# A change to a kernel

A Trainium2 kernel in raw Bass. Each change is traced through the code before it is run; then its result is given, and at the end why.

## The inputs

From the reference program:

~~~python
D_MODEL = 1024
BATCH = 1
SEQ = 256
DEPTH = 1
DEC_BATCH = 1
DEC_SEQ = 1024
PAST_LEN = 512
GRID_W = 64
D_CONV = 512
CONV_WIDTH = 31
N_HEADS_NA = 8
HEAD_DIM = 64
D_ATTN = N_HEADS_NA * HEAD_DIM
NA_ROWS_MAX = 8
NA_COLS = 16
N_EXPERTS = 16
D_EXPERT = 2048
EC_CAPACITY = 2
N_MOD = 6
EPS = 1e-6
D_IN = 2 * D_CONV + 3 * D_ATTN + 2 * D_MODEL
kernel_name = "hybrid_conformer_natten_ec_diffusion_step"
_drawn_inputs = setup_inputs
def setup_inputs(seed: int = 0) -> dict:
    key = jax.random.key(seed)
    ks = jax.random.split(key, 24)
    def nrm(k, shape, scale):
        return jax.random.normal(k, shape, jnp.float32) * scale
    L = DEPTH
    return {
        'x_prompt': nrm(ks[0], (BATCH, SEQ, D_MODEL), 1.0),
        'x_sample': nrm(ks[1], (DEC_BATCH, DEC_SEQ, D_MODEL), 1.0),
        'cache_ctx_k': nrm(ks[2], (DEC_BATCH, L, PAST_LEN, N_HEADS_NA, HEAD_DIM), 1.0),
        'cache_ctx_v': nrm(ks[3], (DEC_BATCH, L, PAST_LEN, N_HEADS_NA, HEAD_DIM), 1.0),
        'c': nrm(ks[4], (DEC_BATCH, D_MODEL), 1.0),
        'c_ctx': nrm(ks[5], (D_MODEL,), 1.0),
        'w_ada': nrm(ks[6], (L, D_MODEL, N_MOD * D_MODEL), 0.5 * D_MODEL ** -0.5),
        'b_ada': nrm(ks[7], (L, N_MOD * D_MODEL), 0.02),
        'norm1_g': 1.0 + nrm(ks[8], (L, D_MODEL), 0.02),
        'w_in': nrm(ks[9], (L, D_MODEL, D_IN), D_MODEL ** -0.5),
        'conv_dw_w': nrm(ks[10], (L, CONV_WIDTH, D_CONV), CONV_WIDTH ** -0.5),
        'conv_dw_b': nrm(ks[11], (L, D_CONV), 0.02),
        'conv_ln_g': 1.0 + nrm(ks[12], (L, D_CONV), 0.02),
        'conv_ln_b': nrm(ks[13], (L, D_CONV), 0.02),
        'w_conv_pw': nrm(ks[14], (L, D_CONV, D_MODEL), D_CONV ** -0.5),
        'na_rpb': nrm(ks[15], (L, N_HEADS_NA, 2 * NA_ROWS_MAX - 1, 2 * NA_COLS - 1), 0.1),
        'w_attn_o': nrm(ks[16], (L, D_ATTN, D_MODEL), D_ATTN ** -0.5),
        'w_out': nrm(ks[17], (L, D_MODEL, D_MODEL), D_MODEL ** -0.5),
        'norm2_g': 1.0 + nrm(ks[18], (L, D_MODEL), 0.02),
        'w_router': nrm(ks[19], (L, D_MODEL, N_EXPERTS), D_MODEL ** -0.5),
        'w_gate_e': nrm(ks[20], (L, N_EXPERTS, D_MODEL, D_EXPERT), D_MODEL ** -0.5),
        'w_up_e': nrm(ks[21], (L, N_EXPERTS, D_MODEL, D_EXPERT), D_MODEL ** -0.5),
        'w_down_e': nrm(ks[22], (L, N_EXPERTS, D_EXPERT, D_MODEL), D_EXPERT ** -0.5),
        'final_g': 1.0 + nrm(ks[23], (D_MODEL,), 0.02),
    }
def setup_inputs(seed=0):
    import zlib
    import numpy as np
    out = dict(_drawn_inputs(seed))
    spreads = {}
    factors = {'cache_ctx_k': 6.553,
     'cache_ctx_v': 5.582,
     'norm1_g': 3.104,
     'conv_dw_b': 8.0,
     'conv_ln_g': 8.0,
     'conv_ln_b': 8.0,
     'na_rpb': 174.183,
     'norm2_g': 7.209,
     'final_g': 23.729}
    for name, (base, spread) in spreads.items():
        noise = np.random.default_rng([zlib.crc32(name.encode()), seed]).standard_normal(out[name].shape)
        drawn = base * np.exp(spread * noise) if base else spread * noise
        out[name] = __import__('jax').numpy.asarray(drawn.astype(out[name].dtype))
    for name, factor in factors.items():
        out[name] = (out[name] * factor).astype(out[name].dtype)
    return out
~~~

## The kernel

This version passes the check below. Parts that the changes do not touch are left out, as marked.

~~~python
from contextlib import ExitStack
import numpy as np
import concourse.bass as bass
from concourse import mybir
ALU = mybir.AluOpType
ACT = mybir.ActivationFunctionType
F32 = mybir.dt.float32
F32R = mybir.dt.float32r
U32 = mybir.dt.uint32
AX_X = mybir.AxisListType.X
ds = bass.ds
P = 128
D = 1024
KD = D // P
TS, TP = 1024, 256
T = TS + TP
NT = T // P
GRID_W = 64
ROWS = TS // GRID_W
PAST = 512
DC = 512
KC = DC // P
TAPS = 31
PAD = TAPS // 2
DH = 64
HEADS = 8
# ... lines 27 to 32 left out
MASKED = -1e30
RPB_R, RPB_C = 15, 31
SLOTS = 14
# ... lines 36 to 40 left out
PAIRS = []
# ... lines 42 to 45 left out
def window_masks():
# ... lines 47 to 49 left out
    col = np.where((kc >= start) & (kc < start + 16), 0.0, MASKED).astype(np.float32)
# ... lines 51 to 54 left out
def backbone(nc, A, O):
    ctx = ExitStack()
    with ctx:
        def sem(name):
            return ctx.enter_context(nc.semaphore(name))
        arena_at = -(-nc.sbuf_base // 32) * 32
        arena = ctx.enter_context(nc.sbuf_tensor("arena", [P, 53120], F32))
        def at(off, *dims):
            n = int(np.prod(dims))
            v = arena[:, off:off + n]
            if len(dims) == 1:
                return v
            names = "abcd"[:len(dims)]
            return v.rearrange(f"p ({' '.join(names)}) -> p {' '.join(names)}",
                               **{k: d for k, d in zip(names, dims)})
        def rounded_at(name, off, *dims):
            v = nc.alloc_sbuf_tensor_at(name, [P, int(np.prod(dims))], F32R, offset=arena_at + 4 * off)
            return v[:, :].rearrange("p (a b) -> p a b", a=dims[0])
# ... lines 73 to 79 stand in the diff
        hT = at(HT, KD, T)
        conv = at(CONV, KC, CONV_W)
        glu = at(GLU, KC, GLU_W)
        qT = at(Q, KC, T)
        kT = at(K, KC, T)
        vtok = at(V, NT, DC)
        xin = at(K, NT, D)
        ws = [at(R + 2048 * i, KD, 256) for i in range(4)]
        sg = at(R + 8192, 2, 512)
        sq = [at(R + 7168, KC, 512), at(R + 2048, KC, 512)]
        rs = at(GLU + 2944, T)
        bias = [[(at(GLU + 2944 * i + 1472 * h, SLOTS, GRID_W), at(GLU + 2944 * i + 1472 * h + 896, 9, GRID_W))
# ... lines 92 to 101 stand in the diff
        wm = [at(R + 3072 * i, 24, P) for i in range(2)]
        w_up = [rounded_at(f"w_up{i}", R + 6144 + 2048 * i, 16, P) for i in range(2)]
        w_down = [rounded_at(f"w_down{i}", R + 3072 * i, 16, P) for i in range(2)]
# ... lines 105 to 144 left out
        C = R + 10240
        def const(*dims):
            nonlocal C
            v = at(C, *dims)
            C += int(np.prod(dims))
            return v
        ident, ones = const(P), const(P)
# ... lines 152 to 156 left out
        dw = const(KC, TAPS)
        wr = const(KD, NE)
        ss, std, rstd = const(NT), const(NT), const(NT)
        eps = const(1)
# ... lines 161 to 175 stand in the diff
        modrow = at(C + P + DC, 2, 256)
        braw = at(C, 2, SLOTS, GRID_W)
        mask = at(C + 2 * SLOTS * GRID_W, 10, GRID_W)
        gs = [at(GLU + 4096, 2, 512), at(C, 2, 512)]
# ... lines 180 to 193 left out
        rpbp = nc.dram_tensor("rpbp", (RP + NR + RP,), F32, kind="Internal")
        rpbp_ap = rpbp.ap()
        w_in = A["w_in"][0].rearrange("(k p) n -> p k n", p=P)
        w_ada = A["w_ada"][0].rearrange("(k p) n -> p k n", p=P)
# ... lines 198 to 207 left out
        ws_in = [sem(f"ws_in{i}") for i in range(4)]
        wm_in = [sem(f"wm_in{i}") for i in range(2)]
        slot_in = [sem(f"slot_in{i}") for i in range(6)]
        bias_in, b14_ok = sem("bias_in"), sem("b14_ok")
# ... lines 212 to 220 left out
        pads, u_ready, sg_ok, u_free, qk_free = (sem(n) for n in ("pads", "u_ready", "sg_ok", "u_free", "qk_free"))
        v_ready, v_done = sem("v_ready"), sem("v_done")
        chain = sem("chain")
        conv_done = sem("conv_done")
# ... lines 225 to 232 stand in the diff
        wh_ok, wl_ok, hh_ok, hl_ok = sem("wh_ok"), sem("wl_ok"), sem("hh_ok"), sem("hl_ok")
# ... lines 234 to 239 left out
        xhat_out, state_out, y_out = sem("xhat_out"), sem("state_out"), sem("y_out")
# ... lines 241 to 245 left out
        ht_ready, hhi_ok, hlo_ok = sem("ht_ready"), sem("hhi_ok"), sem("hlo_ok")
# ... lines 247 to 303 stand in the diff
        @block.sync
        def _(sp):
            def vec(name, row):
                n = int(np.prod(A[name].shape)) // P
                flat = A[name]
                while len(flat.shape) > 1:
                    flat = flat[0]
                sp.dma_start(rows[row:row + n, :], flat.rearrange("(k p) -> k p", p=P)).then_inc(rows_in, 16)
            for name, key in (("c", "c"), ("c_ctx", "ctx"), ("norm1_g", "n1"), ("norm2_g", "n2"), ("b_ada", "bada"),
                              ("conv_dw_b", "dwb"), ("conv_ln_g", "lng"), ("conv_ln_b", "lnb")):
                vec(name, CV[key])
            sp.dma_start(dwr[0:TAPS, :], A["conv_dw_w"][0]).then_inc(dwr_in, 16)
# ... lines 316 to 329 stand in the diff
            sp.dma_start(rpbp_ap[RP + NR:].rearrange("(a b) -> a b", a=1), eps_zero[0:1, 0:RP]).then_inc(rpb_done, 16)
            sp.dma_start(rpbp_ap[RP:RP + NR].rearrange("(a b) -> a b", a=HEADS),
                         A["na_rpb"][0].rearrange("h r c -> h (r c)")).then_inc(rpb_done, 16)
            for j in range(8):
# ... lines 334 to 336 left out
                n0 = 2 * DC * (j // 4) + P * (j % 4)
                ws_load(j % 2, w_in, n0, n0 + DC)
# ... lines 339 to 345 stand in the diff
            sp.wait_ge(dw_ok, 1)
            sp.wait_ge(colv_ok, 1)
            sp.dma_start(mask, A["window_masks"]).then_inc(mask_in, 16)
            def load_bias(hp):
                for h in range(2):
                    for half in range(2):
                        off = RP + (1 - half) * RPB_C + 15 - (GRID_W - 1)
                        src = bass.AP(rpbp, off + (2 * hp + h) * RPB_R * RPB_C,
                                      [[1, GRID_W], [RPB_C, SLOTS], [1, GRID_W]])
                        sp.dma_start(braw[64 * half:64 * half + 64, h, :, :], src).then_inc(bias_in, 16)
# ... lines 356 to 360 left out
            sp.dma_start(O["state_k"][0, 0].rearrange("(t p) h d -> p t (h d)", p=P), kst).then_inc(state_out, 16)
            sp.wait_ge(v_done, 20)
            sp.dma_start(O["state_v"][0, 0].rearrange("(t p) h d -> p t (h d)", p=P), vtok[:, 8:10, :]).then_inc(state_out, 16)
            sp.wait_ge(ln_var, 2)
            sp.dma_start(vc, A["cache_ctx_v"][0, 0].rearrange("(t p) h d -> p t (h d)", p=P)).then_inc(vc_in, 16)
# ... lines 366 to 380 stand in the diff
                with sp.Fori(0, 3) as i:
# ... lines 382 to 445 left out
        def _(pool):
            nc.gpsimd.memset(ident, 0.0).then_inc(idents, 1)
# ... lines 448 to 451 left out
            nc.gpsimd.affine_select(out=ident, in_=ident, compare_op=ALU.not_equal, fill=1.0, base=0,
                                    pattern=[[-1, P]], channel_multiplier=1).then_inc(idents, 1)
# ... lines 454 to 492 stand in the diff
                    nc.gpsimd.indirect_dma_start(
                        out=xg[0:cap, i, :], out_offset=None, in_=xhat,
                        in_offset=bass.IndirectOffsetOnAxis(ap=gidx[0:cap, i:i + 1].bitcast(U32), axis=0)).then_inc(gathered, 16)
            def scatter(e):
                pool.wait_ge(ye_ok, e * 3 + 3)
                pool.wait_ge(sidx_ok, e + 1)
                pool.sem_inc(pool_turn, 1)
                nc.gpsimd.indirect_dma_start(
                    out=yacc, out_offset=bass.IndirectOffsetOnAxis(ap=sidx[:, 0:1].bitcast(U32), axis=0),
                    in_=ye, in_offset=None, compute_op=ALU.add).then_inc(scattered, 16)
                nc.gpsimd.indirect_dma_start(
                    out=yacc.rearrange("t (n c) -> (t n) c", n=4),
                    out_offset=bass.IndirectOffsetOnAxis(ap=sidx[:, 1:2].bitcast(U32), axis=0),
                    in_=yep, in_offset=None, compute_op=ALU.add).then_inc(scattered, 16)
# ... lines 507 to 514 left out
        def _(pe):
            def mm(out, lhsT, rhs, start, stop):
                return nc.tensor.matmul(out, lhsT, rhs, start=start, stop=stop)
            def tr(out, in_, n):
                return nc.tensor.transpose(out, in_, ident[0:n, 0:n])
# ... lines 520 to 600 left out
            for tc, (t0, n) in enumerate(TOK):
# ... lines 602 to 605 left out
                if tc < 2:
                    for h in (2 * tc, 2 * tc + 1):
                        if h < 2:
                            pe.wait_ge(ks_done, h + 1)
                        else:
                            pe.wait_ge(kc_done, h - 1)
                        for t in range(PAST // P):
                            last = tr(bank[6 + h % 2][:, P * t:P * t + P], kraw[:, t, P * h:P * h + P], P)
                        last.then_inc(kc_ready, 1)
            pe.wait_ge(kc_done, 4)
# ... lines 616 to 681 stand in the diff
                        pe.wait_ge(wm_in[s], i * 64 + (256 * tc + 64))
                        pe.wait_ge(m_free, i * 2 + (8 * tc + s + 1))
                        for which, k0, src, c0 in ((2, 16, conv, CONV_AT[tc]), (3, 20, qT, t0)):
# ... lines 685 to 855 left out
        def _(act):
# ... lines 857 to 936 left out
            for t in range(2):
                act.wait_ge(ks_ready, t + 1)
                A_(kst[:, t, :], bank[6 + t][:, :], ACT.Copy).then_inc(ks_done, 1)
# ... lines 940 to 948 left out
            for tc, (t0, n) in enumerate(TOK):
                c0 = CONV_AT[tc]
                for k in range(KC):
                    act.wait_ge(ln_norm, 4 * tc + k + 1)
                    last = A_(conv[:, k, c0:c0 + n], conv[:, k, c0:c0 + n], ACT.Silu, scale=colv[:, CV["lng"] + k:CV["lng"] + k + 1],
# ... lines 954 to 1002 stand in the diff
            def sigmoids(s, n, before):
                act.wait_ge(m_ready, before + 1)
# ... lines 1005 to 1012 stand in the diff
                    A_(h_up[q][:, :, 0:n], hT[:, 2 * q:2 * q + 2, t0:t0 + n], ACT.Copy).then_inc(hh_ok, 1)
# ... lines 1014 to 1082 left out
            def xe_leave(e, c0, c1):
                for c in range(c0, c1):
                    act.wait_ge(tin_ready, e * 16 + 8)
                    A_(xeT[:, c, :], bank[c // 4][:, P * (c % 4):P * (c % 4) + P], ACT.Identity,
                       bias=sh2[:, c, 0:1], scale=A2[:, c, 0:1]).then_inc(xe_act, 1)
# ... lines 1088 to 1149 left out
        def _(dve):
            V_ = nc.vector
            steps = [0]
# ... lines 1153 to 1218 left out
            base = steps[0]
# ... lines 1220 to 1231 left out
            for tc, (t0, n) in enumerate(TOK):
                c0 = CONV_AT[tc]
                dve.wait_ge(ln_sum, tc + 1)
                for k in range(KC):
                    V_.scalar_tensor_tensor(out=conv[:, k, c0:c0 + n], in0=bank[2 * tc][:, 0:n], scalar=-1.0 / DC,
                                            in1=conv[:, k, c0:c0 + n], op0=ALU.mult, op1=ALU.add).then_inc(ln_mid, 1)
            for tc, (t0, n) in enumerate(TOK):
# ... lines 1239 to 1242 left out
                link(V_.reciprocal(rs[:, t0:t0 + n], rs[:, t0:t0 + n]))
                for k in range(KC):
                    V_.tensor_tensor(conv[:, k, c0:c0 + n], conv[:, k, c0:c0 + n], rs[:, t0:t0 + n], ALU.mult).then_inc(ln_norm, 1)
            dve.wait_ge(ada_copied, 26)
# ... lines 1247 to 1313 stand in the diff
            def gated(s, t0, n, c, before):
# ... lines 1315 to 1317 left out
                last.then_inc(m_free, 1)
                dve.wait_ge(m_free, before + 3)
                V_.tensor_tensor(merged[:, ds(c, 1), t0:t0 + n].rearrange("p a n -> p (a n)"),
                                 gs[s][:, 0, 0:n], gs[s][:, 1, 0:n], ALU.add).then_inc(m_done, 1)
# ... lines 1322 to 1418 left out
            src = [affT[0:GP, 0:TS // 2], work[0:GP, :]]
# ... lines 1420 to 1548 left out
~~~

## The check

Each version is built for the chip and then run in the instruction-level simulator with its race detector on. The run must end, and the outputs must be finite and agree with the reference within bounds. A version can fail by a data race, a semaphore race, a deadlock, NaN or inf, wrong values, a read of memory that it has not written, or a refusal by the build. The simulator fills memory that was never written with NaN and refuses most reads of bytes that still belong to an earlier tile.

## Change 1, to the kernel above

~~~diff
--- before.py
+++ after.py
@@ -73,7 +73,8 @@
         def plain_at(name, off, *dims):
             v = nc.alloc_sbuf_tensor_at(name, [P, int(np.prod(dims))], F32, offset=arena_at + 4 * off)
             return v[:, :].rearrange("p (a b) -> p a b", a=dims[0])
-        bank = [ctx.enter_context(nc.psum_tensor(f"bank{i}", [P, 512], F32)) for i in range(8)]
+        psum = ctx.enter_context(nc.psum_tensor("bank", [P, 8 * 512], F32))
+        bank = [psum[:, 512 * i:512 * i + 512] for i in range(8)]
         HT, CONV, GLU = 0, 10240, 15480
         Q, K, V = 21400, 26520, 31640
         R = 36760
@@ -92,10 +93,8 @@
                  for h in range(2)] for i in range(2)]
         kcT = at(R, KC, PAST)
         vc = at(R + 2048, PAST // P, DC)
-        S = at(R + 4096, 2, 576)
-        Pr = at(R + 5248, 2, 1088)
-        PT = at(R + 7424, 2, 1152)
-        qz = at(R + 9728, 4, P)
+        PT = at(R + 4096, 2, 9 * P)
+        Ploc = [[at(R + 6400 + 1152 * i + 576 * h, 576) for h in range(2)] for i in range(2)]
         kraw = at(R + 4096, PAST // P, DC)
         kst = at(R + 6144, 2, DC)
         merged = at(K, KD, T)
@@ -161,15 +160,16 @@
         small = const(3, 16)
         marks = const(16)
         eps_zero = const(64)
-        otok = const(2, P)
-        mx, nmx, sums = const(2, 3), const(2), const(4, 2)
-        rsum, rinv = const(4), const(4)
+        mx, nmx, sums = const(2, 2, 2), const(2, 2), const(2, 2, 2)
+        rsum, recip = const(2, 2), const(2, 2)
+        rinv, over = const(2, P), const(2, P)
         lg, aff = const(NT, NE), const(NT, NE)
         gT, iT = const(2, NE), const(2, NE + 1)
         gidx, sidx = const(2), const(2)
         GP = 2 * 32 + NE
         vals, valsR, idxu = const(P), const(P), const(P)
         idxf, idxfR = const(P), const(P)
+        Pctx = [[at(R + 8704, PAST), at(R + 9216, PAST)], [at(R + 9728, PAST), at(C - 5 * P, PAST)]]
         half_off, quarter = const(1), const(1)
         iP = const(NE)
         rows, dwr = at(C, P), at(C + P, DC)
@@ -225,8 +225,9 @@
         kc_ready, kc_done, ks_ready, ks_done = sem("kc_ready"), sem("kc_done"), sem("ks_ready"), sem("ks_done")
         ln_sum, ln_mid, ln_sq, ln_var, ln_std, ln_norm, ln_done = (
             sem(n) for n in ("ln_sum", "ln_mid", "ln_sq", "ln_var", "ln_std", "ln_norm", "ln_done"))
-        bias_ok, qz_ok = sem("bias_ok"), sem("qz_ok")
-        s_ready, s_added, nmax_ok, p_ok = sem("s_ready"), sem("s_added"), sem("nmax_ok"), sem("p_ok")
+        bias_ok = sem("bias_ok")
+        s_rem, s_loc, s_ctx, s_added = sem("s_rem"), sem("s_loc"), sem("s_ctx"), sem("s_added")
+        c_max, nmax_ok, p_ok = sem("c_max"), sem("nmax_ok"), sem("p_ok")
         tg_ready, tg_act, tg_dve, o_done = sem("tg_ready"), sem("tg_act"), sem("tg_dve"), sem("o_done")
         m_ready, m_sig, m_done = sem("m_ready"), sem("m_sig"), sem("m_done")
         up6, down6 = sem("up6"), sem("down6")
@@ -247,57 +248,44 @@
         pr_ready, pv_ok, pt_ready, psil_ok, hp_ok = (sem(n) for n in ("pr_ready", "pv_ok", "pt_ready", "psil_ok", "hp_ok"))
         ye_ok, sidx_ok, scattered = sem("ye_ok"), sem("sidx_ok"), sem("scattered")
         sq8, std8, y_ok = sem("sq8"), sem("std8"), sem("y_ok")
-        pe_turn, pool_turn = sem("pe_turn"), sem("pool_turn")
-        m_free, vv_ready, s_part, sum_ok, rinv_ok = (sem(n) for n in ("m_free", "vv_ready", "s_part", "sum_ok", "rinv_ok"))
+        pool_turn = sem("pool_turn")
+        m_free, vv_ready, sum_ok, recip_ok, rinv_ok = (sem(n) for n in ("m_free", "vv_ready", "sum_ok", "recip_ok", "rinv_ok"))
         rinv6, router = sem("rinv6"), sem("router")
-        UNITS = []
-        for i, (r0, nr, sl) in enumerate(PAIRS):
-            UNITS += [(i, r0 * GRID_W, nr, sl, hd) for hd in range(2)]
-        for i in range(TP // P):
-            UNITS += [(len(PAIRS) + i, TS, 0, 0, hd) for hd in range(2)]
-        NU = len(UNITS)
-        LOCAL_UNITS = 2 * len(PAIRS)
-        def blocks(u):
-            qt, tok, nr, _, _ = UNITS[u]
+        HP = HEADS // 2
+        TILES = [(i, r0 * GRID_W, nr, sl) for i, (r0, nr, sl) in enumerate(PAIRS)]
+        TILES += [(len(PAIRS) + i, TS, 0, 0) for i in range(TP // P)]
+        NTL = len(TILES)
+        NP = HP * NTL
+        LOC = [TILES[g % NTL][2] > 0 for g in range(NP)]
+        NLOC = sum(LOC)
+        LOC0 = [sum(LOC[:g]) for g in range(NP + 1)]
+        def groups(g):
+            nr = TILES[g % NTL][2]
             if nr == 0:
-                return [[(b * P, P, ("v", tok // P + b)) for b in range(TP // P)]]
-            g = [[(b * P, P, ("v", tok // P + b)) for b in range(4)],
-                 [(576 + b * P, P, ("c", b)) for b in range(4)]]
-            if nr == 9:
-                g.append([(512, GRID_W, ("v", tok // P + 4))])
-            return g
-        GROUPS = []
-        def order():
-            out = [("S", 0)]
-            for u in range(NU):
-                if u + 1 < NU:
-                    out.append(("S", u + 1))
-                if u >= 1:
-                    out.append(("V", u - 1))
-                out.append(("T", u))
-                if u >= 3 and u % 2:
-                    out.append(("O", (u - 3) // 2))
-            out += [("V", NU - 1), ("O", NU // 2 - 1)]
-            return out
-        ORDER = order()
-        for kind, n in ORDER:
-            if kind == "T":
-                GROUPS += [("P", n, g) for g in range(len(blocks(n)))]
-            if kind == "O":
-                GROUPS.append(("O", n, 0))
-        NG = len(GROUPS)
-        assert NG % 3 == 0, NG
-        BY_DVE = [k == "P" and g == 0 for k, _, g in GROUPS]
-        NG_DVE, NG_ACT = sum(BY_DVE), NG - sum(BY_DVE)
-        def group_done_at(eng, hh, par, i):
-            n = sum(x == BY_DVE[i] for x in BY_DVE[:i + 1])
-            if BY_DVE[i]:
-                eng.wait_ge(tg_dve, hh * (2 * NG_DVE) + (par * NG_DVE + n))
-            else:
-                eng.wait_ge(tg_act, hh * (2 * NG_ACT) + (par * NG_ACT + n))
-        def groups_before(eng, hh, par):
-            eng.wait_ge(tg_dve, hh * (2 * NG_DVE) + par * NG_DVE)
-            eng.wait_ge(tg_act, hh * (2 * NG_ACT) + par * NG_ACT)
+                return [("P", True), ("R", False)]
+            return [("LA", True), ("CA", False), ("LB", True), ("CB", True), ("R", False)]
+        GROUPS = [(g, kind, by_dve) for g in range(NP) for kind, by_dve in groups(g)]
+        GROUP_AT = {(g, kind): i for i, (g, kind, _) in enumerate(GROUPS)}
+        RING = []
+        for g in range(NP):
+            RING += [(g, kind) for kind, _ in groups(g)] + [(g, "O")]
+        RING_AT = {use: i for i, use in enumerate(RING)}
+        NG_DVE = sum(by_dve for _, _, by_dve in GROUPS)
+        NG_ACT = len(GROUPS) - NG_DVE
+        def ring_bank(use):
+            return bank[5 + RING_AT[use] % 3]
+        def group_done(eng, g, kind):
+            i = GROUP_AT[g, kind]
+            by_dve = GROUPS[i][2]
+            eng.wait_ge(tg_dve if by_dve else tg_act, sum(d == by_dve for _, _, d in GROUPS[:i + 1]))
+        def ring_free(eng, use):
+            i = RING_AT[use] - 3
+            if i >= 0:
+                g, kind = RING[i]
+                if kind == "O":
+                    eng.wait_ge(o_done, g + 1)
+                else:
+                    group_done(eng, g, kind)
         block = ctx.enter_context(nc.Block())
         def tile_groups():
             return [(c, tc) for tc in range(3) for c in range(KD)]
@@ -316,14 +304,17 @@
             def ws_load(s, src, n0, n1):
                 sp.dma_start(ws[s][:, :, 0:P], src[:, :, ds(n0, P)]).then_inc(ws_in[s], 16)
                 sp.dma_start(ws[s][:, :, P:2 * P], src[:, :, ds(n1, P)]).then_inc(ws_in[s], 16)
+            def ada_load(s, n0):
+                for k0 in range(0, KD, 4):
+                    sp.dma_start(ws[s][:, k0:k0 + 4, :], w_ada[:, k0:k0 + 4, ds(n0, 2 * P)]).then_inc(ws_in[s], 16)
             for s in range(4):
-                ws_load(s, w_ada, 256 * s, 256 * s + P)
+                ada_load(s, 256 * s)
                 if s < 3:
                     x_rows = A["x_sample"][0, 512 * s:512 * s + 512] if s < 2 else A["x_prompt"][0]
                     sp.dma_start(xin[:, 4 * s:min(4 * s + 4, NT), :], x_rows.rearrange("(t p) d -> p t d", p=P)).then_inc(x_in[s], 16)
             for s in range(4):
                 sp.wait_ge(ada_ready, s + 1)
-                ws_load(s, w_ada, 1024 + 256 * s, 1024 + 256 * s + P)
+                ada_load(s, 1024 + 256 * s)
             sp.dma_start(wr, A["w_router"][0].rearrange("(k p) n -> p k n", p=P)).then_inc(wr_in, 16)
             sp.wait_ge(rpb_zero, 1)
             sp.dma_start(rpbp_ap[0:RP].rearrange("(a b) -> a b", a=1), eps_zero[0:1, 0:RP]).then_inc(rpb_done, 16)
@@ -339,7 +330,7 @@
                 for a in range(2):
                     n = 8 + 2 * j + a
                     sp.wait_ge(ada_ready, n - 1)
-                    ws_load(2 + a, w_ada, 256 * n, 256 * n + P)
+                    ada_load(2 + a, 256 * n)
             for jj in range(2):
                 sp.wait_ge(u_ready, 6 * (7 + jj))
                 ws_load(jj, w_in, 2048 + 256 * jj, 2048 + 256 * jj + P)
@@ -366,15 +357,15 @@
             for hp in range(1, 4):
                 sp.wait_ge(b14_ok, 2 * hp)
                 load_bias(hp)
-            sp.wait_ge(o_done, 4 * NU // 2)
-            sp.wait_ge(tg_act, 4 * NG_ACT)
-            sp.wait_ge(tg_dve, 4 * NG_DVE)
+            sp.wait_ge(o_done, NP)
+            sp.wait_ge(tg_act, NG_ACT)
+            sp.wait_ge(tg_dve, NG_DVE)
             sp.wait_ge(state_out, 32)
             def wm_load(s, n0):
                 for k0, nk, src in ((0, 8, w_in[:, :, ds(n0 + 2560, P)]), (8, 8, w_in[:, :, ds(n0 + 3584, P)]),
                                     (16, 4, w_pw[:, :, ds(n0, P)]), (20, 4, w_ao[:, :, ds(n0, P)])):
                     sp.dma_start(wm[s][:, k0:k0 + nk, :], src).then_inc(wm_in[s], 16)
-            sp.wait_ge(vv_ready, 4 * NU)
+            sp.wait_ge(vv_ready, NP)
             wm_load(0, 0)
             wm_load(1, P)
             for tc in range(3):
@@ -454,39 +445,52 @@
             nc.gpsimd.memset(eps_zero[0:1, :], 0.0).then_inc(rpb_zero, 1)
             nc.gpsimd.memset(glu, 0.0).then_inc(pads, 1)
             pool.wait_ge(conv_done, 1)
-            nc.gpsimd.memset(qz, 0.0).then_inc(qz_ok, 1)
-            pool.wait_ge(qz_ok, 1)
-            pool.wait_ge(qk_free, 15)
             pool.wait_ge(mask_in, 16)
-            for hh in range(2):
-                for par in range(2):
-                    pool.wait_ge(bias_in, hh * 128 + (64 * par + 64))
-                    if hh == 0 and par == 1:
+            def bias_rows(hp, h):
+                m = mask[:, 0:1, :].to_broadcast((P, SLOTS, GRID_W))
+                nc.gpsimd.tensor_tensor(bias[hp % 2][h][0], braw[:, h, :, ::-1], m, ALU.add).then_inc(b14_ok, 1)
+            def bias_nine(hp, h):
+                b14, b9 = bias[hp % 2][h]
+                pool.wait_ge(b14_ok, 2 * hp + h + 1)
+                if h == 0:
+                    nc.gpsimd.tensor_tensor(b9, b14[:, 2:11, :], mask[:, 1:10, :], ALU.add).then_inc(bias_ok, 1)
+                else:
+                    nc.gpsimd.tensor_tensor(b9[:, 1:9, :], b14[:, 2:10, :], mask[:, 1:9, :], ALU.add).then_inc(bias_ok, 1)
+                    nc.gpsimd.tensor_tensor(b9[:, 0:1, :], b14[:, 10:11, :], mask[:, 9:10, :], ALU.add).then_inc(bias_ok, 1)
+            pool.wait_ge(bias_in, 64)
+            for h in range(2):
+                bias_rows(0, h)
+            for h in range(2):
+                bias_nine(0, h)
+            for g in range(NP):
+                hp, i = divmod(g, NTL)
+                pool.wait_ge(p_ok, 2 * g + 2)
+                if g >= 2:
+                    group_done(pool, g - 2, "R")
+                if LOC[g]:
+                    nc.gpsimd.tensor_tensor(rsum[:, g % 2, :], sums[:, g % 2, :, 0], sums[:, g % 2, :, 1], ALU.add).then_inc(sum_ok, 1)
+                else:
+                    nc.gpsimd.tensor_copy(rsum[:, g % 2, :], sums[:, g % 2, :, 1]).then_inc(sum_ok, 1)
+                pool.wait_ge(recip_ok, g + 1)
+                nc.gpsimd.tensor_copy(rinv[:, g % 2, :].rearrange("p (a n) -> p a n", a=2),
+                                      recip[:, g % 2, :].unsqueeze(2).to_broadcast((P, 2, DH))).then_inc(rinv_ok, 1)
+                if hp + 1 < HP and i == 1:
+                    pool.wait_ge(bias_in, 64 * hp + 128)
+                    if hp == 0:
                         pool.wait_ge(ln_norm, 12)
-                    pool.wait_ge(qz_ok, (2 * hh + par) * NU + 1)
-                    for h in range(2):
-                        m = mask[:, 0:1, :].to_broadcast((P, SLOTS, GRID_W))
-                        nc.gpsimd.tensor_tensor(bias[par][h][0], braw[:, h, :, ::-1], m, ALU.add).then_inc(b14_ok, 1)
-                    pool.wait_ge(b14_ok, hh * 4 + (2 * par + 2))
-                    for h in range(2):
-                        b14, b9 = bias[par][h]
-                        nc.gpsimd.tensor_tensor(b9, b14[:, 2:11, :], mask[:, 1:10, :], ALU.add).then_inc(bias_ok, 1)
-                    for u in range(NU):
-                        qt, _, _, _, hd = UNITS[u]
-                        if hh or par or u >= 4:
-                            pool.wait_ge(s_ready, (2 * hh + par) * NU + u - 3)
-                        if u == 0:
-                            pool.wait_ge(bias_ok, hh * 4 + (2 * par + 2))
-                        pool.wait_ge(qz_ok, (2 * hh + par) * NU + u + 1)
-                        half = slice(64 * hd, 64 * hd + 64)
-                        nc.gpsimd.tensor_copy(qz[half, u % 4, :],
-                                              qT[half, 2 * hh + par, qt * P:qt * P + P]).then_inc(qz_ok, 1)
+                    else:
+                        pool.wait_ge(s_added, 2 * LOC0[NTL * hp])
+                    bias_rows(hp + 1, 0)
+                if hp + 1 < HP and i == 2:
+                    bias_rows(hp + 1, 1)
+                if hp + 1 < HP and i in (3, 4):
+                    bias_nine(hp + 1, i - 3)
             pool.wait_ge(xhat_out, 16 * NT)
             for tc, (_, n) in enumerate(TOK):
                 pool.wait_ge(x1_out[tc], 16 * (n // P))
             def gather(e):
                 pool.wait_ge(gidx_ok, e + 1)
-                if not isinstance(e, int):
+                if e > 0:
                     pool.wait_ge(tin_ready, e * 16)
                 pool.sem_inc(pool_turn, 1)
                 for i, cap in enumerate((CAP_S, CAP_P)):
@@ -616,66 +620,91 @@
             pe.wait_ge(ln_mid, 12)
             pe.wait_ge(ln_std, 3)
             pe.wait_ge(vc_in, 16)
-            SL, SC, TB, OB = (0, 1), (2, 3), (4, 5, 6), 7
-            def head_pair(t, tile_of, hp):
-                return t[:, ds(hp, 1), tile_of].rearrange("p a n -> p (a n)")
-            with pe.Fori(0, 2) as hh:
-                for par in range(2):
-                    hp = hh * 2 + par
-                    su = hh * (2 * NU) + par * NU
-                    sl_ = hh * (2 * LOCAL_UNITS) + par * LOCAL_UNITS
-                    gcount = 0
-                    for kind, u in ORDER:
-                        qt, tok, nr, _, hd = UNITS[min(u, NU - 1)]
-                        if kind == "S":
-                            pe.wait_ge(qz_ok, su + (u + 2))
-                            if u >= 2:
-                                pe.wait_ge(p_ok, su + (u - 1))
-                            if nr:
-                                if u >= 1:
-                                    pe.wait_ge(s_added, sl_ + u)
-                                w = nr * GRID_W // 2
-                                for b in range(2):
-                                    mm(bank[SL[b]][:, 0:w], qz[:, u % 4, :], head_pair(kT, slice(tok + b * w, tok + b * w + w), hp), True, True)
-                                last = mm(bank[SC[u % 2]][:, 0:PAST], qz[:, u % 4, :], head_pair(kcT, slice(0, PAST), hp), True, True)
-                            else:
-                                last = mm(bank[SC[u % 2]][:, 0:TP], qz[:, u % 4, :], head_pair(kT, slice(TS, T), hp), True, True)
-                            last.then_inc(s_ready, 1)
-                        if kind == "T":
-                            pe.wait_ge(p_ok, su + (u + 1))
-                            for g in blocks(u):
-                                if gcount >= 3:
-                                    group_done_at(pe, hh, par, gcount - 3)
-                                elif gcount == 0 and par:
-                                    groups_before(pe, hh, par)
-                                if g[0][1] < P:
-                                    pe.sem_inc(pe_turn, 1)
-                                for b, (col, n, _) in enumerate(g):
-                                    last = tr(bank[TB[gcount % 3]][0:n, P * b:P * b + P], Pr[:, u % 2, col:col + n], P)
-                                last.then_inc(tg_ready, 1)
-                                gcount += 1
-                        if kind == "V":
-                            g0 = GROUPS.index(("P", u, 0))
-                            flat = [(i, b, blk) for i, g in enumerate(blocks(u)) for b, blk in enumerate(g)]
-                            if hd == 0:
-                                pe.wait_ge(o_done, hh * NU + (par * NU // 2 + u // 2))
-                            seen = -1
-                            for m, (i, b, (col, n, (src, st))) in enumerate(flat):
-                                if i != seen:
-                                    group_done_at(pe, hh, par, g0 + i)
-                                    seen = i
-                                vsrc = vc if src == "c" else vtok
-                                last = mm(bank[OB][:, DH * hd:DH * hd + DH], PT[0:n, u % 2, P * (4 * i + b):P * (4 * i + b) + P],
-                                          vsrc[0:n, st, ds(hp * P + DH * hd, DH)], m == 0, m == len(flat) - 1)
-                            last.then_inc(vv_ready, 1)
-                        if kind == "O":
-                            pe.wait_ge(o_done, hh * NU + (par * NU // 2 + u + 1))
-                            group_done_at(pe, hh, par, gcount - 3)
-                            tr(bank[TB[gcount % 3]][:, 0:P], otok[:, u % 2, :], P).then_inc(tg_ready, 1)
-                            gcount += 1
-                groups_before(pe, hh, 2)
-            pe.wait_ge(tg_act, 4 * NG_ACT)
-            pe.wait_ge(tg_dve, 4 * NG_DVE)
+            HALF = (slice(0, DH), slice(DH, P))
+            def scores_local(g):
+                hp = g // NTL
+                qt, tok, nr, _ = TILES[g % NTL]
+                if LOC0[g]:
+                    pe.wait_ge(s_added, 2 * LOC0[g])
+                q = [qT[HALF[h], hp, P * qt:P * qt + P] for h in range(2)]
+                k = [kT[HALF[h], hp, tok:tok + nr * GRID_W] for h in range(2)]
+                if nr == 9:
+                    mm(bank[1][:, 0:64], q[0], k[0][:, 512:576], True, True).then_inc(s_rem, 1)
+                last = mm(bank[2][:, :], q[1], k[1][:, 0:512], True, True)
+                last = mm(bank[0][:, :], q[0], k[0][:, 0:512], True, True)
+                if nr == 9:
+                    pe.wait_ge(s_rem, sum(TILES[x % NTL][2] == 9 for x in range(g + 1)))
+                    last = mm(bank[1][:, 448:512], q[1], k[1][:, 512:576], True, True)
+                last.then_inc(s_loc, 1)
+            def scores_context(g):
+                hp = g // NTL
+                qt, tok, nr, _ = TILES[g % NTL]
+                if g:
+                    pe.wait_ge(p_ok, 2 * g)
+                for h in range(2):
+                    keys = kcT[HALF[h], hp, :] if nr else kT[HALF[h], hp, TS:T]
+                    last = mm(bank[3 + h][:, 0:PAST if nr else TP], qT[HALF[h], hp, P * qt:P * qt + P], keys, True, True)
+                last.then_inc(s_ctx, 1)
+            def turn_weights(g):
+                nr = TILES[g % NTL][2]
+                for kind, _ in groups(g):
+                    h = 1 if kind[1:] == "B" or kind == "P" else 0
+                    pe.wait_ge(p_ok, 2 * g + (2 if kind in ("R", "P") else h + 1))
+                    ring_free(pe, (g, kind))
+                    out = ring_bank((g, kind))
+                    if kind == "P":
+                        for h in range(2):
+                            for b in range(2):
+                                last = tr(out[:, 256 * h + P * b:256 * h + P * b + P], Pctx[g % 2][h][:, P * b:P * b + P], P)
+                    elif kind == "R":
+                        if nr == 9:
+                            tr(out[0:64, 0:P], Ploc[g % 2][0][:, 512:576], P)
+                            tr(out[0:64, P:2 * P], Ploc[g % 2][1][:, 0:64], P)
+                        pe.wait_ge(rinv_ok, g + 1)
+                        last = mm(out[:, 2 * P:3 * P],
+                                  rinv[:, g % 2, :], ident, True, True)
+                    else:
+                        src = Pctx[g % 2][h]
+                        if kind[0] == "L":
+                            src = Ploc[g % 2][h][:, 64:576] if nr == 9 and h else Ploc[g % 2][h][:, 0:512]
+                        for b in range(4):
+                            last = tr(out[:, P * b:P * b + P], src[:, P * b:P * b + P], P)
+                    last.then_inc(tg_ready, 1)
+            def weigh(g):
+                hp = g // NTL
+                qt, tok, nr, _ = TILES[g % NTL]
+                ring_free(pe, (g, "O"))
+                out = ring_bank((g, "O"))
+                if nr:
+                    parts = [(b, vtok, tok // P + b) for b in range(4)] + [(4 + b, vc, b) for b in range(4)]
+                    if nr == 9:
+                        parts.append((8, vtok, tok // P + 4))
+                else:
+                    parts = [(b, vtok, tok // P + b) for b in range(2)]
+                    group_done(pe, g, "P")
+                for m, (b, src, t) in enumerate(parts):
+                    for h in range(2):
+                        if nr and b in (0, 4):
+                            group_done(pe, g, "LC"[b // 4] + "AB"[h])
+                        if b == 8 and h == 0:
+                            group_done(pe, g, "R")
+                        last = mm(out[HALF[h], 0:P], src[:, t, P * hp + DH * h:P * hp + DH * h + DH], PT[:, h, P * b:P * b + P],
+                           m == 0, m == len(parts) - 1)
+                last.then_inc(vv_ready, 1)
+            scores_local(0)
+            scores_context(0)
+            for g in range(NP + 1):
+                if g:
+                    turn_weights(g - 1)
+                if g + 1 < NP and LOC[g + 1]:
+                    scores_local(g + 1)
+                if g:
+                    weigh(g - 1)
+                if g + 1 < NP:
+                    scores_context(g + 1)
+            pe.wait_ge(o_done, NP)
+            pe.wait_ge(tg_act, NG_ACT)
+            pe.wait_ge(tg_dve, NG_DVE)
             for tc, (t0, n) in enumerate(TOK):
                 with pe.Fori(0, 4) as i:
                     for s in range(2):
@@ -954,49 +983,37 @@
                               bias=colv[:, CV["lnb"] + k:CV["lnb"] + k + 1])
                 last.then_inc(ln_done, 1)
             act.wait_ge(state_out, 32)
-            SC, TB = (2, 3), (4, 5, 6)
-            plan = []
-            for kind, n in ORDER:
-                if kind == "S" and n >= 0:
-                    plan.append(("E", n))
-                if kind == "T":
-                    plan += [("G", GROUPS.index(("P", n, g))) for g in range(len(blocks(n)))]
-                if kind == "O":
-                    plan.append(("G", GROUPS.index(("O", n, 0))))
-            with act.Fori(0, 2) as hh:
-                for par in range(2):
-                    hp = hh * 2 + par
-                    su = hh * (2 * NU) + par * NU
-                    for kind, n in plan:
-                        if kind == "E":
-                            u = n
-                            nr = UNITS[u][2]
-                            act.wait_ge(nmax_ok, su + (u + 1))
-                            gprev = GROUPS.index(("P", u - 2, len(blocks(u - 2)) - 1)) + 1 if u >= 2 else 0
-                            if u >= 4:
-                                act.wait_ge(sum_ok, su + (u - 3))
-                            if u >= 2:
-                                act.wait_ge(tg_ready, hh * (2 * NG) + (par * NG + gprev))
-                            if nr:
-                                act.wait_ge(s_added, hh * (2 * LOCAL_UNITS) + (par * LOCAL_UNITS + u + 1))
-                                A_(Pr[:, u % 2, 0:nr * GRID_W], S[:, u % 2, 0:nr * GRID_W], ACT.Exp, bias=nmx[:, u % 2:u % 2 + 1],
-                                   accum_out=sums[:, u % 4, 0:1])
-                                A_(Pr[:, u % 2, 576:576 + PAST], bank[SC[u % 2]][:, 0:PAST], ACT.Exp, bias=nmx[:, u % 2:u % 2 + 1],
-                                   accum_out=sums[:, u % 4, 1:2]).then_inc(p_ok, 1)
-                            else:
-                                A_(Pr[:, u % 2, 0:TP], bank[SC[u % 2]][:, 0:TP], ACT.Exp, bias=nmx[:, u % 2:u % 2 + 1],
-                                   accum_out=sums[:, u % 4, 1:2]).then_inc(p_ok, 1)
-                        elif not BY_DVE[n]:
-                            what, m, g = GROUPS[n]
-                            act.wait_ge(tg_ready, hh * (2 * NG) + (par * NG + n + 1))
-                            src = bank[TB[n % 3]]
-                            if what == "O":
-                                A_(qT[:, ds(hp, 1), P * m:P * m + P].rearrange("p a n -> p (a n)"), src[:, 0:P], ACT.Copy).then_inc(tg_act, 1)
-                            else:
-                                if m >= 2:
-                                    act.wait_ge(vv_ready, su + (m - 1))
-                                blk = blocks(m)[g]
-                                A_(PT[0:blk[0][1], m % 2, 512 * g:512 * g + P * len(blk)], src[0:blk[0][1], 0:P * len(blk)], ACT.Copy).then_inc(tg_act, 1)
+            def exponentials(g):
+                act.wait_ge(nmax_ok, g + 1)
+                if g >= 2:
+                    act.wait_ge(sum_ok, g - 1)
+                nr = TILES[g % NTL][2]
+                for h in range(2):
+                    m = nmx[:, g % 2, h:h + 1]
+                    if nr:
+                        A_(Ploc[g % 2][h][:, 0:64 * nr], Ploc[g % 2][h][:, 0:64 * nr], ACT.Exp, bias=m, accum_out=sums[:, g % 2, h, 0:1])
+                    n = PAST if nr else TP
+                    A_(Pctx[g % 2][h][:, 0:n], bank[3 + h][:, 0:n], ACT.Exp, bias=m, accum_out=sums[:, g % 2, h, 1:2]).then_inc(p_ok, 1)
+            def leave_ring(g, kind):
+                act.wait_ge(tg_ready, GROUP_AT[g, kind] + 1)
+                src = ring_bank((g, kind))
+                if kind == "R":
+                    if TILES[g % NTL][2] == 9:
+                        A_(PT[0:64, :, 8 * P:9 * P], src[0:64, 0:2 * P].rearrange("p (a n) -> p a n", a=2), ACT.Copy)
+                    if g >= 2:
+                        act.wait_ge(o_done, g - 1)
+                    A_(over[:, g % 2, :], src[:, 2 * P:3 * P], ACT.Copy).then_inc(tg_act, 1)
+                else:
+                    h, o = int(kind[1] == "B"), 512 if kind[0] == "C" else 0
+                    A_(PT[:, h, o:o + 512], src, ACT.Copy).then_inc(tg_act, 1)
+            for g in range(NP + 1):
+                mine = [kind for kind, by_dve in groups(g - 1) if not by_dve] if g else []
+                for kind in mine[0:1]:
+                    leave_ring(g - 1, kind)
+                if g < NP:
+                    exponentials(g)
+                for kind in mine[1:]:
+                    leave_ring(g - 1, kind)
             def weight_hi(s, loads):
                 act.wait_ge(wm_in[s], loads)
                 A_(w_up[s], wm[s][:, 0:16, :], ACT.Copy).then_inc(wh_ok, 1)
@@ -1005,8 +1022,9 @@
                 act.wait_ge(m_done, before + 1)
                 for g in range(2):
                     A_(gs[s][:, g, 0:n], bank[4 * s + g][:, 0:n], ACT.Sigmoid).then_inc(m_sig, 1)
-            act.wait_ge(s_added, 4 * LOCAL_UNITS)
-            act.wait_ge(tg_act, 4 * NG_ACT)
+            act.wait_ge(s_added, 2 * NLOC)
+            act.wait_ge(tg_act, NG_ACT)
+            act.wait_ge(vv_ready, NP)
             def h_hi(tc):
                 t0, n = TOK[tc]
                 for q in range(KD // 2):
@@ -1247,67 +1265,58 @@
             link(V_.tensor_tensor(mod[:, 16:48, :], modraw[:, 16:48, :], bcast(CV["bada"] + 16, 32), ALU.add))
             link(V_.scalar_tensor_tensor(out=A2, in0=sc2, scalar=1.0, in1=bcast(CV["n2"], KD), op0=ALU.add, op1=ALU.mult))
             V_.memset(marks[:, 5:6], 0.0).then_inc(mod2_ok, 1)
-            SL, SC, TB, OB = (0, 1), (2, 3), (4, 5, 6), 7
-            plan = []
-            for kind, n in ORDER:
-                if kind == "S":
-                    plan.append(("M", n))
-                if kind == "T":
-                    plan.append(("G", GROUPS.index(("P", n, 0))))
-                if kind == "V":
-                    plan.append(("D", n))
-            base = steps[0]
-            with dve.Fori(0, 2) as hh:
-                for par in range(2):
-                    hp = hh * 2 + par
-                    su = hh * (2 * NU) + par * NU
-                    link_n = [base]
-                    dve.wait_ge(bias_ok, hh * 4 + (2 * par + 2))
-                    for kind, n in plan:
-                        if kind == "M":
-                            u = n
-                            _, _, nr, sl, hd = UNITS[u]
-                            dve.wait_ge(s_ready, su + (u + 1))
-                            if u >= 2:
-                                dve.wait_ge(p_ok, su + (u - 1))
-                            sc_bank = bank[SC[u % 2]]
-                            if nr:
-                                w = nr * GRID_W // 2
-                                V_.tensor_reduce(mx[:, u % 2, 2:3], sc_bank[:, 0:PAST], AX_X, ALU.max).then_inc(s_part, 1)
-                                for b in range(2):
-                                    bt = bias[par][hd][0][:, sl - 1:sl - 1 + nr, :] if nr == 8 else bias[par][hd][1]
-                                    bt = bt.rearrange("p a n -> p (a n)")[:, b * w:b * w + w]
-                                    V_.tensor_tensor_reduce(S[:, u % 2, b * w:b * w + w], bank[SL[b]][:, 0:w], bt, 1.0, MASKED,
-                                                            ALU.add, ALU.max, mx[:, u % 2, b:b + 1]).then_inc(s_added if b else s_part, 1)
-                                dve.wait_ge(s_added, hh * (2 * LOCAL_UNITS) + (par * LOCAL_UNITS + u + 1))
-                                V_.tensor_reduce(nmx[:, u % 2:u % 2 + 1], mx[:, u % 2, 0:3], AX_X, ALU.max, negate=True).then_inc(nmax_ok, 1)
-                            else:
-                                V_.tensor_reduce(nmx[:, u % 2:u % 2 + 1], sc_bank[:, 0:TP], AX_X, ALU.max, negate=True).then_inc(nmax_ok, 1)
-                        if kind == "G":
-                            what, m, g = GROUPS[n]
-                            dve.wait_ge(tg_ready, hh * (2 * NG) + (par * NG + n + 1))
-                            if m >= 2:
-                                dve.wait_ge(vv_ready, su + (m - 1))
-                            blk = blocks(m)[0]
-                            V_.tensor_copy(PT[:, m % 2, 0:P * len(blk)], bank[TB[n % 3]][:, 0:P * len(blk)]).then_inc(tg_dve, 1)
-                            dve.wait_ge(p_ok, su + (m + 1))
-                            if UNITS[m][2]:
-                                V_.tensor_tensor(rsum[:, m % 4:m % 4 + 1], sums[:, m % 4, 0:1], sums[:, m % 4, 1:2], ALU.add).then_inc(sum_ok, 1)
-                            else:
-                                V_.tensor_copy(rsum[:, m % 4:m % 4 + 1], sums[:, m % 4, 1:2]).then_inc(sum_ok, 1)
-                            dve.wait_ge(sum_ok, su + (m + 1))
-                            V_.reciprocal(rinv[:, m % 4:m % 4 + 1], rsum[:, m % 4:m % 4 + 1]).then_inc(rinv_ok, 1)
-                        if kind == "D" and n % 2:
-                            m = n // 2
-                            dve.wait_ge(vv_ready, su + (n + 1))
-                            dve.wait_ge(rinv_ok, su + (n + 1))
-                            if m >= 2:
-                                dve.wait_ge(tg_ready, hh * (2 * NG) + (par * NG + GROUPS.index(("O", m - 2, 0)) + 1))
-                            for hd in range(2):
-                                u = n - 1 + hd
-                                last = V_.tensor_scalar(otok[:, m % 2, DH * hd:DH * hd + DH], bank[OB][:, DH * hd:DH * hd + DH],
-                                                        rinv[:, u % 4:u % 4 + 1], None, ALU.mult)
-                            last.then_inc(o_done, 1)
+            dve.wait_ge(state_out, 32)
+            dve.wait_ge(kc_done, 4)
+            V_.memset(PT[64:P, :, 8 * P:9 * P], 0.0)
+            def add_bias(g):
+                hp = g // NTL
+                qt, tok, nr, sl = TILES[g % NTL]
+                if g % NTL == 0:
+                    dve.wait_ge(bias_ok, 3 * hp + 3)
+                dve.wait_ge(s_loc, LOC0[g] + 1)
+                for h in range(2):
+                    b14, b9 = bias[hp % 2][h]
+                    bt = (b14[:, sl - 1:sl - 1 + nr, :] if nr == 8 else b9).rearrange("p a n -> p (a n)")
+                    src = psum[:, 0:64 * nr] if h == 0 else psum[:, 3 * 512 - 64 * nr:3 * 512]
+                    V_.tensor_tensor_reduce(Ploc[g % 2][h][:, 0:64 * nr], src, bt, 1.0, MASKED, ALU.add, ALU.max,
+                                            mx[:, g % 2, h, 0:1]).then_inc(s_added, 1)
+            def context_max(g, h):
+                n = PAST if TILES[g % NTL][2] else TP
+                V_.tensor_reduce(mx[:, g % 2, h, 1:2], bank[3 + h][:, 0:n], AX_X, ALU.max).then_inc(c_max, 1)
+            def leave_ring(g, kind):
+                dve.wait_ge(tg_ready, GROUP_AT[g, kind] + 1)
+                src = ring_bank((g, kind))
+                if kind == "P":
+                    V_.tensor_copy(PT[:, :, 0:256], src.rearrange("p (a n) -> p a n", a=2)).then_inc(tg_dve, 1)
+                else:
+                    h, o = int(kind[1] == "B"), 512 if kind[0] == "C" else 0
+                    V_.tensor_copy(PT[:, h, o:o + 512], src).then_inc(tg_dve, 1)
+            add_bias(0)
+            for g in range(NP + 1):
+                mine = [kind for kind, by_dve in groups(g - 1) if by_dve] if g else []
+                if g:
+                    dve.wait_ge(sum_ok, g)
+                    V_.reciprocal(recip[:, (g - 1) % 2, :], rsum[:, (g - 1) % 2, :]).then_inc(recip_ok, 1)
+                if g < NP:
+                    dve.wait_ge(s_ctx, g + 1)
+                    context_max(g, 0)
+                for kind in mine[0:1]:
+                    leave_ring(g - 1, kind)
+                if g < NP:
+                    context_max(g, 1)
+                    dve.wait_ge(c_max, 2 * g + 2)
+                    mine_at = slice(0, 2) if LOC[g] else slice(1, 2)
+                    V_.tensor_reduce(nmx[:, g % 2, :], mx[:, g % 2, :, mine_at], AX_X, ALU.max, negate=True).then_inc(nmax_ok, 1)
+                for kind in mine[1:]:
+                    leave_ring(g - 1, kind)
+                if g + 1 < NP and LOC[g + 1]:
+                    add_bias(g + 1)
+                if g:
+                    qt = TILES[(g - 1) % NTL][0]
+                    dve.wait_ge(vv_ready, g)
+                    out = ring_bank((g - 1, "O"))
+                    group_done(dve, g - 1, "R")
+                    V_.tensor_tensor(qT[:, (g - 1) // NTL, P * qt:P * qt + P], out[:, 0:P], over[:, (g - 1) % 2, :], ALU.mult).then_inc(o_done, 1)
             def weight_lo(s, tiles):
                 dve.wait_ge(wh_ok, tiles)
                 V_.tensor_tensor(w_down[s], wm[s][:, 0:16, :], w_up[s].bitcast(F32), ALU.subtract).then_inc(wl_ok, 1)
~~~

### Trace

1. The hunks, in order.
- `psum` becomes one tensor and `bank[i]` are slices of it.
- `S`, `Pr`, `qz` go. `PT` moves to R+4096; `Ploc` is new at R+6400.
- `otok` goes. `mx`, `sums`, `rsum`, `recip` gain a head axis; `rinv`, `over` are [P,2,128]; `Pctx` is new.
- New semaphores: `s_rem`, `s_loc`, `s_ctx`, `c_max`, `recip_ok`.
- `TILES`, `GROUPS` and `RING` (banks 5 to 7) replace `UNITS`.
- Sync: `ada_load`, new final counts.
- GpSimd: bias building, `rsum`, `rinv`; its `qk_free` wait goes.
- TensorE, ScalarE, VectorE: attention unrolled over g, both heads together.

2. Layout, in words from R. `PT` 4096..6400, `Ploc` 6400..8704, `Pctx` 8704..10240; these abut. `Pctx[1][1]` at `C - 5 * P` starts at `valsR`, 512 words, which belong to routing. C grows by 256 words; the total cannot be formed. `ada_load` issues two DMAs of 16 over 256 contiguous columns, so the `ws_in` counts and data are unchanged.

3. Counts. `ROWS` is 16, so 8 local tiles and 2 prompt tiles follow: NTL=10, NP=40, NLOC=32. `PAIRS` is left out. `bias_nine` increments 1+2 per pair, matching `bias_ok >= 3*hp+3`. `b14_ok` gains 2 per pair, matching `sp.wait_ge(b14_ok, 2 * hp)`.

4. Does the removed `qk_free` wait leave `qT` unguarded? TensorE now reads it directly after `kc_done >= 4`. Its printed lines hold no wait on `qk_free`, and the earlier TensorE lines are left out, so this stays open.

5. Does any engine wait in a cycle? Ring positions for g=0: LA 0 (bank 5), CA 1 (6), LB 2 (7), CB 3 (5), R 4 (6), O 5 (7). TensorE's trip 1 runs `turn_weights(0)`. CB needs VectorE's LA copy, which follows `sum_ok >= 1` and `s_ctx >= 2`; `scores_context(1)` was issued in trip 0 behind `p_ok >= 2`. R needs ScalarE's CA copy, first in its trip, and `rinv_ok >= 1`, which follows VectorE's reciprocal. ScalarE's R copy follows `exponentials(1)`, needing `nmax_ok >= 2`, which VectorE gives after the LA copy. `scores_local(2)` needs `s_added >= 4`, issued at the end of VectorE's trip 0. For g=8 (positions 48 to 50), ScalarE's first item is R(8); its `o_done >= 7` is long given. `scores_local(10)` needs `s_added >= 16`, given with `add_bias(7)`. `bias_nine(1,1)` runs at g=4, before `add_bias(10)`. No cycle appears.

6. Is `Ploc[g%2]` overwritten early? `add_bias(2)` writes `Ploc[0]` after `s_loc >= 3`. That increment sits on a matmul issued after the transposes of `turn_weights(0)`, and the Trainium skill, in PSUM — Partial Sum Buffer, states that matmuls complete in program order. ScalarE's in-place Exp of g=0 precedes them through `p_ok`. The overwrite is ordered. `exponentials(1)` waits `nmax_ok >= 2`; the `nmx` reduce waits only `c_max >= 4`. For g=0: `add_bias(0)` writes `Ploc` and `mx[..,0]`, increments `s_added`; no VectorE or ScalarE line waits on it before the reduce or Exp. TensorE's `scores_local(1)` waits `s_added >= 2`, but before the reduce VectorE's trip 0 waits on TensorE through `s_ctx >= 1` only, from `scores_context(0)`, issued earlier. The old code had `dve.wait_ge(s_added, ...)` before the reduce and `act.wait_ge(s_added, ...)` before Exp. What remains is `c_max >= 2`, incremented by later VectorE instructions. The same page calls the VectorE queue strict FIFO, and the wait is on completion of instructions behind `add_bias`. This orders it if completion follows the queue, the pattern that `last.then_inc(o_done, 1)` also needed.

7. `Pctx[g%2]`: `exponentials(2)` follows `nmax_ok >= 3`, hence `s_ctx >= 3`, issued after `turn_weights(0)`. Banks 3 and 4: `scores_context(g)` waits `p_ok >= 2g`, which follows both `context_max` reads through `nmax_ok`. Both close.

8. `PT` has no parity axis now. VectorE's LA copy for g=1 waits on `tg_ready` from `turn_weights(1)`, issued in trip 2 after `weigh(0)` of trip 1, so those reads are done. The memset of `PT[64:P, :, 8*P:9*P]` precedes the LA copy that `weigh` waits on; ScalarE writes partitions 0..63 there. Block 8 multiplies 128 rows of `vtok[:, tok//P+4]`; zeros meet written values. The memset overlays `kst` from R+6144 and waits `state_out >= 32`; the state DMAs are both counted.

9. Small tensors. `sums`: `exponentials(g)` waits `sum_ok >= g-1`. `rsum[g%2]`: reciprocal g-2 done, since GpSimd waited `recip_ok`. `recip`: rewritten after `sum_ok`, an increment from a later GpSimd instruction than the `rinv` copy, on the same partitions. `rinv`: `group_done(pool, g - 2, "R")` covers the matmul. `over`: `o_done >= g-1`. `nmx[g%2]`, `mx`: `s_ctx >= g+1` implies `p_ok >= 2g`. `qT` writeback for tile g follows `vv_ready`, after its score reads. On `bias`, b9 reads wait `b14_ok`; `bias[hp%2]` rewrite waits `s_added`. In `bias_nine` for h=1 the two writes are disjoint.

10. PSUM legality. `src = psum[:, 0:576]` spans banks 0 and 1; for h=1, columns 960..1536 cover `bank[1][:, 448:512]` then bank 2, so `Ploc[..][1][:, 0:64]` holds the ninth row, matching `b9[:, 0:1]` from slot 10 and the R transpose. The two bank 1 writes come from row tiles 0 and 64, separated by the `s_rem` wait; the second `start` clears bits only. Heads elsewhere use banks 0/2 and 3/4. In `weigh`, the two groups write partitions 0..63 and 64..127 of one bank, different quadrants, so their `start` flags are independent. The R group writes single-shot results. The final multiply has one PSUM input. `rinv.T` puts head 0 in partitions 0..63, matching `out`.

11. ScalarE against VectorE in one bank. VectorE's `context_max(g,*)` on banks 3/4 precede Exp. Ring banks have one reader per use. O(0) in bank 7 waits LB's copy; LA(1), position 6, bank 5, waits CB(0); LB(1), position 8, waits `o_done >= 1`. First uses, positions 0 to 2, follow `kc_done >= 4`. After a prompt tile: P(8) 48, R 49, O 50, P(9) 51 waits P(8)'s copy. In the R copy, the `PT` block-8 ACT carries no increment, but the following copy does. Every reuse has a wait.

12. Exit. `wm_load` overwrites R..R+6144 after `vv_ready >= NP`; `w_up` at R+6144 is written after the added `vv_ready` wait. TensorE waits `o_done >= NP` before reading `qT`. The `gather` test `e > 0` needs an integer; its caller is left out.

13. Weighing. No count mismatch, cycle or illegal operand was found. The riskiest accesses are the `nmx` reduce and Exp reading `mx` and `Ploc` at g=0 without `s_added`, closed by `dve.wait_ge(c_max, 2 * g + 2)`; a race there is the likeliest failure. The `qT` read of step 4 comes second and rests on unseen lines. The version is expected to pass.

Verdict before the run: it passes the check (chance of passing: 62 in 100).

### Result

The version passed the check. It also gave the right result on a Trainium2 chip.

## Why change 1 passed

A near version failed with a data race:

~~~text
PsumBankConflict: PSUM bank conflict (core 0): PE WRITE(bank) and the earlier PE WRITE(bank) both use PSUM bank 1, partitions 0-31, and nothing orders them: the earlier instruction is PE instruction #943 and engine PE is only synchronized with PE instructions through #933. PSUM collision: two Tensor Engine matmuls from different row tiles (stationary operands at SBUF partitions 0 and 64, tiling mode 64x128) write the same PSUM bank quadrant (partitions 0-127 and 0-127) without ordering. The PE array runs different row tiles of one tiling mode concurrently; on trn2 this is NRT error 1004 (PSUM_COLLISION) at 4 or more fp32 columns per matmul and silently wrong sums at 1-2 columns.
[cut]
~~~

From that version to this one:

~~~diff
--- before.py
+++ after.py
@@ -227,5 +227,6 @@
             sem(n) for n in ("ln_sum", "ln_mid", "ln_sq", "ln_var", "ln_std", "ln_norm", "ln_done"))
         bias_ok = sem("bias_ok")
-        s_loc, s_ctx, s_added, c_max, nmax_ok, p_ok = (sem(n) for n in ("s_loc", "s_ctx", "s_added", "c_max", "nmax_ok", "p_ok"))
+        s_rem, s_loc, s_ctx, s_added = sem("s_rem"), sem("s_loc"), sem("s_ctx"), sem("s_added")
+        c_max, nmax_ok, p_ok = sem("c_max"), sem("nmax_ok"), sem("p_ok")
         tg_ready, tg_act, tg_dve, o_done = sem("tg_ready"), sem("tg_act"), sem("tg_dve"), sem("o_done")
         m_ready, m_sig, m_done = sem("m_ready"), sem("m_sig"), sem("m_done")
@@ -629,8 +630,9 @@
                 k = [kT[HALF[h], hp, tok:tok + nr * GRID_W] for h in range(2)]
                 if nr == 9:
-                    mm(bank[1][:, 0:64], q[0], k[0][:, 512:576], True, True)
+                    mm(bank[1][:, 0:64], q[0], k[0][:, 512:576], True, True).then_inc(s_rem, 1)
                 last = mm(bank[2][:, :], q[1], k[1][:, 0:512], True, True)
                 last = mm(bank[0][:, :], q[0], k[0][:, 0:512], True, True)
                 if nr == 9:
+                    pe.wait_ge(s_rem, sum(TILES[x % NTL][2] == 9 for x in range(g + 1)))
                     last = mm(bank[1][:, 448:512], q[1], k[1][:, 512:576], True, True)
                 last.then_inc(s_loc, 1)
~~~

The tightest place is bank 1 in `scores_local`. For a tile with `nr == 9`, each head has 9 × 64 = 576 score columns, one bank plus 64, and both heads put the extra 64 in bank 1: head 0 at `bank[1][:, 0:64]`, head 1 at `bank[1][:, 448:512]`. Their stationary operands `qT[HALF[h], ...]` start at partitions 0 and 64, so the matmuls run on different row tiles and both write partitions 0-127.

The deciding rule comes from the Trainium skill, PSUM — Partial Sum Buffer, and the message agrees: different row tiles of one tiling mode may not write one bank quadrant at once, and software must synchronise them. Disjoint columns and queue order do not suffice, nor do the two matmuls in between.

The near version had neither `.then_inc(s_rem, 1)` nor the wait. Its message names two PE writes to bank 1, stationary operands at partitions 0 and 64, tiling mode 64x128, which fits this pair; instruction #943 is likely the `bank[1][:, 0:64]` matmul. At 64 columns the message predicts error 1004 on trn2 (near version on a chip: not run). Here `pe.wait_ge(s_rem, ...)` counts the nine-row tiles up to g and holds the second write until the first has completed. The passing kernel never met this: `qz[:, u % 4, :]` spanned all 128 partitions.

The trace in hindsight. Step 10 decided it, finding row tiles 0 and 64 in bank 1 separated by the `s_rem` wait, though step 13 ranked other accesses as riskier. Step 2 is false at "C grows by 256 words": removed 256+16+8 = 280, added 20+8+512 = 540, growth 260. Step 2 is also false at "starts at `valsR`": the last five allocations of P words are `vals`, `valsR`, `idxu`, `idxf` and `idxfR`, so `C - 5 * P` starts at `vals`, and the 512 words of `Pctx[1][1]` cover `vals` through `idxf`. Steps 3, 5, 8 (`PAIRS`), 4 (`qk_free`) and 12 (`gather` caller) rested on left-out lines. The simulator pass raised no race at steps 4 and 6 and built `e > 0`; the chip run gave right values, which does not prove the ordering on every schedule.

To carry over. When a change replaces a 128-partition stationary operand by 64-partition slices at partitions 0 and 64, list every PSUM bank quadrant that both slices' matmuls write, and check for a completion semaphore between them even when the columns are disjoint.
